# A change to a kernel

A Trainium2 kernel in Tile for eight cores. Each change is traced through the code before it is run; then its result is given, and at the end why.

## The inputs

From the reference program:

~~~python
D_MODEL = 1024
BATCH = 1
SEQ = 512
DEPTH = 1
GRID_W = 64
CTX_LEN = 256
EPS = 1e-6
N_MOD = 6
SGU_WIDTH = 1024
SGU_CHUNK = 128
SGU_GROUPS = 8
SGU_GROUP_DIM = SGU_WIDTH // SGU_GROUPS
GLA_HEADS = 4
GLA_KEY_DIM = D_MODEL // 2
GLA_VAL_DIM = D_MODEL
GLA_HEAD_K = GLA_KEY_DIM // GLA_HEADS
GLA_HEAD_V = GLA_VAL_DIM // GLA_HEADS
GLA_RANK = 16
GLA_GATE_NORMALIZER = 16.0
GLA_CHUNK = 64
D_FF = 2816
CONV_K = 3
IN_SPLITS = (SGU_WIDTH, SGU_WIDTH, GLA_KEY_DIM, GLA_VAL_DIM, D_MODEL, D_MODEL, GLA_KEY_DIM, GLA_VAL_DIM, 2 * GLA_RANK)
D_IN = sum(IN_SPLITS)
OFF_KVG = sum(IN_SPLITS[:6])
kernel_name = "hybrid_sgu_gla_convglu_prefix_dit"
_drawn_inputs = setup_float32
def setup_float32(seed: int = 0) -> dict:
    key = jax.random.key(0)
    ks = jax.random.split(key, 32)
    def nrm(k, shape, scale):
        return jax.random.normal(k, shape, jnp.float32) * scale
    def gain(k, shape):
        return 1.0 + nrm(k, shape, 0.1)
    D = D_MODEL
    return {
        "x": nrm(ks[0], (BATCH, SEQ, D), 1.0),
        "c": nrm(ks[1], (BATCH, D), 1.0),
        "ctx": nrm(ks[2], (BATCH, CTX_LEN, D), 1.0),
        "c_ctx": nrm(ks[3], (D,), 1.0),
        "w_ada": nrm(ks[4], (DEPTH, D, N_MOD * D), 0.5 * D ** -0.5),
        "b_ada": nrm(ks[5], (DEPTH, N_MOD * D), 0.01),
        "norm1_g": gain(ks[6], (DEPTH, D)),
        "norm2_g": gain(ks[7], (DEPTH, D)),
        "w_in": nrm(ks[8], (DEPTH, D, D_IN), D ** -0.5),
        "sgu_ln_g": gain(ks[9], (DEPTH, SGU_WIDTH)),
        "sgu_ln_b": nrm(ks[10], (DEPTH, SGU_WIDTH), 0.01),
        "sgu_w": nrm(ks[11], (DEPTH, SGU_GROUPS, SGU_CHUNK, SGU_CHUNK), 0.5 * SGU_CHUNK ** -0.5),
        "sgu_b": gain(ks[12], (DEPTH, SGU_GROUPS, SGU_CHUNK)),
        "gla_w2": nrm(ks[13], (DEPTH, 2, GLA_RANK, GLA_KEY_DIM), GLA_RANK ** -0.5),
        "gla_b2": nrm(ks[14], (DEPTH, 2, GLA_KEY_DIM), 0.1),
        "gla_norm_g": gain(ks[15], (DEPTH, GLA_VAL_DIM)),
        "w_br_a": nrm(ks[16], (DEPTH, SGU_WIDTH, D), SGU_WIDTH ** -0.5),
        "w_br_b": nrm(ks[17], (DEPTH, GLA_VAL_DIM, D), GLA_VAL_DIM ** -0.5),
        "w_o": nrm(ks[18], (DEPTH, D, D), D ** -0.5),
        "ffn_w_up": nrm(ks[19], (DEPTH, D, 2 * D_FF), D ** -0.5),
        "ffn_conv_w": nrm(ks[20], (DEPTH, CONV_K, CONV_K, D_FF), 1.0 / CONV_K),
        "ffn_conv_b": nrm(ks[21], (DEPTH, D_FF), 0.01),
        "ffn_w_down": nrm(ks[22], (DEPTH, D_FF, D), D_FF ** -0.5),
        "final_norm_g": gain(ks[23], (D,)),
    }
def setup_float32(seed=0):
    import zlib
    import numpy as np
    out = dict(_drawn_inputs(seed))
    spreads = {}
    factors = {'ctx': 4.032,
     'c_ctx': 6.136,
     'b_ada': 5.034,
     'sgu_ln_g': 8.0,
     'sgu_ln_b': 64.0,
     'sgu_b': 4.652,
     'gla_w2': 2.708,
     'gla_b2': 8.0,
     'gla_norm_g': 5.028,
     'ffn_conv_b': 31.983}
    for name, (base, spread) in spreads.items():
        noise = np.random.default_rng([zlib.crc32(name.encode()), seed]).standard_normal(out[name].shape)
        drawn = base * np.exp(spread * noise) if base else spread * noise
        out[name] = __import__('jax').numpy.asarray(drawn.astype(out[name].dtype))
    for name, factor in factors.items():
        out[name] = (out[name] * factor).astype(out[name].dtype)
    return out
def setup_inputs():
    return {k: jnp.asarray(v).astype(jnp.bfloat16) for k, v in setup_float32(0).items()}
~~~

## The kernel

This version passes the check below.

~~~python
from contextlib import ExitStack
from concourse import mybir
import concourse.bass as bass
BF = mybir.dt.bfloat16
F32 = mybir.dt.float32
I32 = mybir.dt.int32
AF = mybir.ActivationFunctionType
OP = mybir.AluOpType
AX = mybir.AxisListType
ET = mybir.EngineType
RG = [list(range(8))]
C8 = ("core_a", "core_b", "hbm")
EPS = 1e-6
PE0 = (7, 6, 0)
ALIAS = dict(th="hr0", gw="hr1", ca1="xs", ca2="xr", x1="junk", oall0="wba", oall1="wbb", h2r3="hc", h2r2="w_vs", h2r1="w_k", ca0="w_q", h2r0="hT", ysd0="hr0", ysd1="St", yrv0="wv", yrv1="hr1",
             x2="w_q", ge0="w_u", ge1="uT", x2q="kT", x2w="kd", ysd2="wg", yrv2="Eb", yrv3="Ei", ysd3="Ec")
def input_shard_spec():
    return {
        "x": (None, C8, None),
        "c": (None, C8),
        "ctx": (None, C8, None),
        "c_ctx": (C8,),
        "w_ada": (None, C8, None),
        "sgu_ln_g": (None, C8),
        "sgu_ln_b": (None, C8),
        "sgu_w": (None, C8, None, None),
        "sgu_b": (None, C8, None),
        "gla_w2": (None, "hbm", None, ("core_a", "core_b")),
        "gla_b2": (None, "hbm", ("core_a", "core_b")),
        "ffn_conv_w": (None, None, None, C8),
        "ffn_conv_b": (None, C8),
        "ffn_w_down": (None, C8, None),
    }
def kernel(tc, ins, outs):
    nc = tc.nc
    V, S, G, T = nc.vector, nc.scalar, nc.gpsimd, nc.tensor
    pid = nc.partition_id(engines=[ET.SP, ET.DVE])
    x, ctx = ins["x"], ins["ctx"]
    SYNC = mybir.DependencyInfo(mybir.DependencyClass.Sync, mybir.DependencyReason.DATA)
    with tc.sbuf_pool(name="sb", bufs=1) as sb, ExitStack() as es:
        es.enter_context(tc.manual_schedule(engines={ET.PE, ET.DVE, ET.Activation, ET.Pool}))
        pst = es.enter_context(ExitStack())
        pp = [pst.enter_context(tc.psum_pool(name="psA", bufs=4))]
        psv = pst.enter_context(ExitStack())
        pV = psv.enter_context(tc.psum_pool(name="psV", bufs=4))
        def psum(name, shape=(128, 512), dt=F32):
            return pp[0].tile(list(shape), dt, name=name, tag="ps")
        def t_(name, shape, dt=BF):
            return sb.tile(list(shape), dt, name=name, tag=ALIAS.get(name, name))
        class Exchange:
            def __init__(self, items):
                self.items = items
                self.cm = tc.collective(replica_groups=RG, shared_outs=[r for r, _, _ in items], sems=len(items))
                self.cc = self.cm.__enter__()
                self.sems, self.incs = list(self.cc.sems), []
            def send(self):
                r, s, k = self.items[len(self.incs)]
                pat = dict(rearrange="R P S F -> S P R F") if k == "a2a" else dict(repeat="R p f -> S p R f")
                self.incs.append(self.cc.remote_dma_broadcast_einops(r, s, remote_sem=self.sems[len(self.incs)], **pat))
            def close(self):
                while len(self.incs) < len(self.items):
                    self.send()
                for (r, _, _), m, i in zip(self.items, self.sems, self.incs):
                    self.cc.wait_inc(m, i, acquire=[r])
                self.cm.__exit__(None, None, None)
        def xch(items):
            Exchange(items).close()
        def newton(name, src, scale, shape, fill=lambda i: None):
            xx, y, t, w = [t_(f"{name}_{q}", shape, F32) for q in "xytw"]
            V.tensor_scalar(out=xx[:], in0=src, scalar1=scale, scalar2=EPS, op0=OP.mult, op1=OP.add)
            V.tensor_scalar(out=y[:].bitcast(I32), in0=xx[:].bitcast(I32), scalar1=-0.5, scalar2=1597463007.0, op0=OP.mult, op1=OP.add)
            fill(1)
            V.tensor_tensor(out=t[:], in0=y[:], in1=y[:], op=OP.mult)
            fill(2)
            V.tensor_tensor(out=w[:], in0=t[:], in1=xx[:], op=OP.mult)
            V.tensor_scalar(out=t[:], in0=w[:], scalar1=0.375, scalar2=-1.25, op0=OP.mult, op1=OP.add)
            V.tensor_tensor(out=w[:], in0=t[:], in1=w[:], op=OP.mult)
            V.scalar_tensor_tensor(out=y[:], in0=w[:], scalar=1.875, in1=y[:], op0=OP.add, op1=OP.mult)
            return y
        def rsqrt(name, src, n, shape):
            xx, y = t_(f"{name}_x", shape, F32), t_(f"{name}_y", shape, F32)
            V.tensor_scalar(out=xx[:], in0=src, scalar1=n * EPS, scalar2=None, op0=OP.add)
            G.tensor_tensor(out=y[:], in0=xx[:], in1=mhalf[0:shape[0], 0:shape[1]], op=OP.pow)
            return y
        lds = []
        def ld(out, in_, w=4, after=None):
            i = nc.sync.dma_start(out=out, in_=in_)
            if after is not None:
                tc.add_manual_dep(i.ins, after.ins.name, SYNC, reason="behind the row exchange")
            if w and len(lds) >= w:
                tc.add_manual_dep(i.ins, lds[-w].ins.name, SYNC, reason="load window")
            lds.append(i)
        xr = t_("xr", [96, 1024])
        cc2 = t_("cc2", [128, 2])
        vr = t_("vr", [56, 128])
        dum = t_("dum", [128, 1], F32)
        V.memset(dum[:], 0.0)
        mhalf = t_("mhalf", [128, 64], F32)
        V.memset(mhalf[:], -0.5)
        ld(xr[0:64, :], x[0])
        nc.scalar.dma_start(out=xr[64:96, :], in_=ctx[0])
        S.activation(dum[:], dum[:], AF.Tanh)
        nc.sync.dma_start(out=cc2[:, 0:1], in_=ins["c"].rearrange("o p -> p o"))
        nc.gpsimd.dma_start(out=cc2[:, 1:2], in_=ins["c_ctx"].rearrange("(p o) -> p o", o=1))
        wada = t_("wada", [128, 6144])
        ld(wada[:, 0:2048], ins["w_ada"][0][:, 0:2048], 0)
        win = ins["w_in"][0].rearrange("(k p) n -> p k n", p=128)
        wv = t_("wv", [128, 8, 272])
        ld(wv[:, :, 256:272], win[:, :, bass.ds((pid % 2) * 16 + 7168, 16)], 0)
        for h in range(2):
            ld(wv[:, 4 * h:4 * h + 4, 0:256], win[:, 4 * h:4 * h + 4, bass.ds((pid // 2) * 256 + 6144, 256)], 0)
        wk, wq, wu, wvs = [t_("w_" + n, [128, 8, 128]) for n in ("k", "q", "u", "vs")]
        h128 = (pid // 2) * 128
        w2 = t_("w2", [17, 128])
        nc.gpsimd.dma_start(out=vr[0:48, :], in_=ins["b_ada"].rearrange("o (r p) -> (o r) p", p=128))
        nc.gpsimd.dma_start(out=vr[48:56, :], in_=ins["norm1_g"].rearrange("o (r p) -> (o r) p", p=128))
        wg = t_("wg", [128, 8, 384])
        ident, ones, BD = [t_(n, [128, 128]) for n in ("ident", "ones", "BD")]
        mU, mL, mSU, mSL = [t_(n, [128, 128]) for n in ("mU", "mL", "mSU", "mSL")]
        V.memset(ones[:], 1.0)
        for m, op, c in ((ident, OP.is_equal, -1), (mU, OP.is_ge, 1), (mL, OP.is_ge, -1), (mSU, OP.is_gt, 1), (mSL, OP.is_gt, -1)):
            G.affine_select(out=m[:], in_=ones[:], pattern=[[c, 128]], compare_op=op, fill=0.0, base=0, channel_multiplier=-c)
        wu_zero = t_("wu_zero", [128, 512])
        V.memset(wu_zero[:], 0.0)
        fl8 = t_("fl8", [128, 8], F32)
        fl = t_("fl", [128, 2], F32)
        V.memset(fl8[:, 0::2], 0.0)
        V.memset(fl8[:, 1::2], 1.0)
        V.memset(BD[:], 0.0)
        V.memset(BD[0:64, 0:64], 1.0)
        V.memset(BD[64:128, 64:128], 1.0)
        gcol = t_("gcol", [128, 48], F32)
        V.memset(gcol[:, 8:32], 0.0)
        V.memset(gcol[:, 32:48], 0.5)
        V.tensor_copy(out=fl[:, 0:1], in_=fl8[:, bass.ds(pid, 1)])
        V.tensor_scalar(out=fl[:, 1:2], in0=fl[:, 0:1], scalar1=-1.0, scalar2=1.0, op0=OP.mult, op1=OP.add)
        vz = [t_(f"vz{i}", [128, 4, 256]) for i in range(2)]
        V.memset(vz[0][64:128], 0.0)
        V.memset(vz[1][0:64], 0.0)
        lrT = t_("lrT", [17, 6, 128])
        apad = [t_(f"apad{j}", [128, 10, 66]) for j in range(3)]
        TC = t_("TC", [128, 2, 128])
        tmp = t_("tmp", [128, 128])
        mc = t_("mc", [128, 2, 256])
        def blend(out, a, b):
            V.tensor_tensor(out=tmp[:], in0=b[:], in1=a[:], op=OP.subtract)
            V.scalar_tensor_tensor(out=out, in0=tmp[:], scalar=fl[:, 0:1], in1=a[:], op0=OP.mult, op1=OP.add)
        mS = t_("mS", [128, 1, 64])
        def masks():
            blend(TC[:, 0, :], mU, mL)
            V.tensor_tensor(out=TC[:, 0, :], in0=TC[:, 0, :], in1=BD[:], op=OP.mult)
            V.tensor_tensor(out=TC[:, 1, :], in0=BD[:], in1=TC[:, 0, :], op=OP.subtract)
        def masks_c():
            blend(mc[:, 0, 0:128], mSL, mSU)
            V.tensor_copy(out=mc[:, 1, 128:256], in_=mc[:, 0, 0:128])
            V.tensor_scalar(out=mc[:, 0, 128:256], in0=ones[:], scalar1=fl[:, 0:1], scalar2=None, op0=OP.mult)
            V.tensor_scalar(out=mc[:, 1, 0:128], in0=ones[:], scalar1=fl[:, 1:2], scalar2=None, op0=OP.mult)
            for h in (0, 64):
                V.tensor_copy(out=mS[h:h + 64, 0, :], in_=TC[h:h + 64, 0, h:h + 64])
        junk = t_("junk", [128, 1024])
        ss1 = t_("ss1", [96, 1], F32)
        S.activation(junk[0:96, :], xr[:], AF.Square, accum_out=ss1[:])
        sc_e = t_("sc_e", [128, 2], F32)
        S.activation(sc_e[:], cc2[:], AF.Tanh, scale=0.5)
        ad1 = t_("ad1", [128, 32], F32)
        ad1r = t_("ad1r", [128, 8, 32], F32)
        hs = t_("hs", [128, 2, 384])
        hr = [t_(f"hr{h}", [128, 8, 384]) for h in range(2)]
        X1 = Exchange([(ad1r[:], ad1[:], "ag"), (hr[0][:], hs[:, 0, :], "ag"), (hr[1][:], hs[:, 1, :], "ag")])
        rv = rsqrt("rv", ss1[:], 1024, [96, 1])
        V.tensor_scalar(out=sc_e[:], in0=sc_e[:], scalar1=0.5, scalar2=0.5, op0=OP.mult, op1=OP.add)
        scb = t_("scb", [128, 2])
        V.tensor_tensor(out=scb[:], in0=sc_e[:], in1=cc2[:], op=OP.mult)
        ad_p = psum("ad_p", [128, 16, 2])
        for j in range(16):
            T.matmul(ad_p[:, j, :], lhsT=wada[:, j * 128:(j + 1) * 128], rhs=scb[:], start=True, stop=True)
        xs = t_("xs", [96, 1024])
        xs_p = [psum(f"xs_p{h}", [128, 4, 64], BF) for h in range(2)]
        xc_p = [pV.tile([128, 4, 32], BF, name=f"xc_p{h}", tag="pv") for h in range(2)]
        for h in range(2):
            V.tensor_scalar(out=xs[:, h * 512:h * 512 + 512], in0=xr[:, h * 512:h * 512 + 512], scalar1=rv[:], scalar2=32.0, op0=OP.mult, op1=OP.mult)
            if h == 1:
                V.tensor_copy(out=ad1[:], in_=ad_p[:].rearrange("p a b -> p (a b)"))
            for k in range(4):
                T.transpose(xs_p[h][:, k, :], xs[0:64, (4 * h + k) * 128:(4 * h + k + 1) * 128], ident[0:64, 0:64])
            for k in range(4):
                T.transpose(xc_p[h][:, k, :], xs[64:96, (4 * h + k) * 128:(4 * h + k + 1) * 128], ident[64:96, 64:96])
        for h in range(2):
            V.tensor_copy(out=hs[:, h, 0:256].rearrange("p (k c) -> p k c", k=4), in_=xs_p[h][:])
            hcopy = S.copy(out=hs[:, h, 256:384].rearrange("p (k c) -> p k c", k=4), in_=xc_p[h][:])
        X1.close()
        nc.gpsimd.dma_start(out=w2[0:16, :], in_=ins["gla_w2"][0, 0])
        nc.gpsimd.dma_start(out=w2[16:17, :], in_=ins["gla_b2"][0])
        vr2 = t_("vr2", [26, 128])
        nc.gpsimd.dma_start(out=vr2[0:8, :], in_=ins["norm2_g"].rearrange("o (r p) -> (o r) p", p=128))
        nc.gpsimd.dma_start(out=vr2[8:16, :], in_=ins["final_norm_g"].rearrange("(r p) -> r p", p=128))
        nc.gpsimd.dma_start(out=vr2[16:24, :], in_=ins["gla_norm_g"].rearrange("o (r p) -> (o r) p", p=128))
        nc.gpsimd.dma_start(out=vr2[24:25, :], in_=ins["sgu_ln_g"][:, :])
        nc.gpsimd.dma_start(out=vr2[25:26, :], in_=ins["sgu_ln_b"][:, :])
        sw = t_("sw", [128, 128])
        nc.gpsimd.dma_start(out=sw[:], in_=ins["sgu_w"][0, 0])
        bB = t_("bB", [128, 128])
        nc.gpsimd.dma_start(out=bB[:], in_=ins["sgu_ln_b"][0].partition_broadcast(128))
        bsB = t_("bsB", [128, 128])
        nc.gpsimd.dma_start(out=bsB[:], in_=ins["sgu_b"][0, 0].partition_broadcast(128))
        cwr = t_("cwr", [10, 352])
        nc.gpsimd.dma_start(out=cwr[0:9, :], in_=ins["ffn_conv_w"][0].rearrange("a b c -> (a b) c"))
        nc.gpsimd.dma_start(out=cwr[9:10, :], in_=ins["ffn_conv_b"][:, :])
        for wt, base in ((wk, 5632), (wq, 2048), (wvs, 1024), (wu, 0)):
            off = (h128 if base in (2048, 5632) else pid * 128) + base
            for h in range(2):
                ld(wt[:, 4 * h:4 * h + 4], win[:, 4 * h:4 * h + 4, bass.ds(off, 128)], 3, hcopy)
        for k in range(0, 8, 2):
            ld(wg[:, k:k + 2], win[:, k:k + 2, bass.ds(pid * 384 + 2560, 384)])
        for h in range(4):
            ld(wada[:, 2048 + 1024 * h:3072 + 1024 * h], ins["w_ada"][0][:, 2048 + 1024 * h:3072 + 1024 * h])
        wba, wbb, wo = [t_(n, [128, 8, 1024]) for n in ("wba", "wbb", "wo")]
        wos = ins["w_o"][0].rearrange("(k p) n -> p k n", p=128)
        for wt, nm in ((wba, "w_br_a"), (wbb, "w_br_b")):
            src = ins[nm][0].rearrange("(k p) n -> p k n", p=128)
            for k in range(8):
                ld(wt[:, k], src[:, k])
        for k in range(4):
            ld(wo[:, k], wos[:, k])
        wup = t_("wup", [128, 8, 704])
        wdn = t_("wdn", [128, 3, 1024])
        def late_loads(after):
            for k in range(4, 8):
                ld(wo[:, k], wos[:, k], 3, after)
            wus = ins["ffn_w_up"][0].rearrange("(k p) n -> p k n", p=128)
            p352 = pid * 352
            for k in range(0, 8, 2):
                for a in range(2):
                    ld(wup[:, k:k + 2, 352 * a:352 * a + 352], wus[:, k:k + 2, bass.ds(p352 + 2816 * a, 352)])
            for j in range(3):
                n = 128 if j < 2 else 96
                ld(wdn[0:n, j], ins["ffn_w_down"][0][128 * j:128 * j + n])
        v1_p = psum("v1_p", [128, 56], BF)
        T.transpose(v1_p[:], vr[0:56, :], ident[0:56, 0:56])
        vT = t_("vT", [128, 82], F32)
        V.tensor_copy(out=vT[:, 0:56], in_=v1_p[:])
        bada, n1g, n2g, fng = vT[:, 0:48], vT[:, 48:56], vT[:, 56:64], vT[:, 64:72]
        glg, sgg = vT[:, 72:80], vT[:, 80:81]
        def warm(name, lhsT, n):
            p = psum(name)
            for _ in range(n):
                T.matmul(p[:], lhsT=lhsT, rhs=wu_zero[:], start=True, stop=True)
        warm("warm1", hs[:, 1, 0:128], 7)
        m1 = t_("m1", [128, 16, 2], F32)
        V.tensor_reduce(out=m1[:].rearrange("p a b -> p (a b)"), in_=ad1r[:].rearrange("p r f -> p f r"), axis=AX.X, op=OP.add)
        V.tensor_tensor(out=m1[:], in0=m1[:], in1=bada[:, 0:16].unsqueeze(2).to_broadcast([128, 16, 2]), op=OP.add)
        gs = t_("gs", [128, 8, 2], F32)
        V.scalar_tensor_tensor(out=gs[:], in0=m1[:, 8:16, :], scalar=1.0, in1=n1g.unsqueeze(2).to_broadcast([128, 8, 2]), op0=OP.add, op1=OP.mult)
        hT = t_("hT", [128, 8, 8, 64])
        hc = t_("hc", [128, 8, 8, 32])
        for k in range(8):
            src = hr[k // 4]
            j = k % 4
            V.tensor_scalar(out=hT[:, k], in0=src[:, :, j * 64:j * 64 + 64], scalar1=gs[:, k, 0:1], scalar2=m1[:, k, 0:1], op0=OP.mult, op1=OP.add)
            S.activation(hc[:, k], src[:, :, 256 + j * 32:288 + j * 32], AF.Identity, scale=gs[:, k, 1:2], bias=m1[:, k, 1:2])
        V.memset(lrT[:], 1.0)
        for j in range(3):
            V.memset(apad[j][:], 0.0)
        hTf = hT[:].rearrange("p k r c -> p k (r c)")
        hcf = hc[:].rearrange("p k r c -> p k (r c)")
        def rows(t, k):
            return hTf[:, k, t * 128:(t + 1) * 128] if t < 4 else hcf[:, k, (t - 4) * 128:(t - 3) * 128]
        def projT(name, w, rhs, n):
            p = psum(name)
            for k in range(8):
                T.matmul(p[:, 0:n], lhsT=w[:, k, :], rhs=rhs[:, k, :], start=(k == 0), stop=(k == 7))
            return p
        vcx = t_("vcx", [128, 2, 256])
        lr = t_("lr", [128, 6, 16])
        bigp = lambda name, shape: pV.tile(shape, F32, name=name, tag="pv")
        v_p = [bigp(f"v_p{t}", [128, 272])[:] for t in range(4)] + [psum(f"v_p{t}", [128, 272])[:] for t in (4, 5)]
        def val(t, ks):
            for k in ks:
                T.matmul(v_p[t], lhsT=rows(t, k), rhs=wv[:, k, :], start=(k == 0), stop=(k == 7))
        for k in range(7):
            for t in range(4):
                val(t, (k,))
        for t in range(4):
            val(t, (7,))
            V.tensor_copy(out=lr[:, t, :], in_=v_p[t][:, 256:272])
        for t in range(4):
            for i in range(2):
                V.tensor_copy(out=vz[i][64 * i:64 * i + 64, t, :], in_=v_p[t][64 * i:64 * i + 64, 0:256])
        for t in range(4, 6):
            val(t, range(8))
            S.copy(out=lr[:, t, :], in_=v_p[t][:, 256:272])
            S.copy(out=vcx[:, t - 4, :], in_=v_p[t][:, 0:256])
        masks()
        kT = t_("kT", [128, 8, 64])
        kTf = kT[:].rearrange("p n c -> p (n c)")
        kc = t_("kc", [128, 256])
        sp = t_("sp", [128, 6, 128])
        def lr_t(ts):
            p = psum(f"lr_p{ts[0]}", [16, len(ts), 128], BF)
            for i, t in enumerate(ts):
                T.transpose(p[:, i, :], lr[:, t, :], ident[:])
            S.copy(out=lrT[0:16, ts[0]:ts[-1] + 1, :], in_=p[:])
        def decay(ts):
            p = psum(f"z_p{ts[0]}", [128, len(ts), 128])
            for i, t in enumerate(ts):
                T.matmul(p[:, i, :], lhsT=lrT[:, t, :], rhs=w2[:], start=True, stop=True)
            S.activation(sp[:, ts[0]:ts[-1] + 1, :], p[:], AF.Softplus, scale=-1.0)
        lr_t(range(4))
        p = projT("k_p", wk, hTf, 512)
        V.tensor_copy(out=kTf, in_=p[:])
        lr_t(range(4, 6))
        decay(range(4))
        masks_c()
        p = projT("kc_p", wk, hcf, 256)
        V.tensor_copy(out=kc[:], in_=p[:, 0:256])
        decay(range(4, 6))
        mi_p = psum("mi_p", [128, 184], BF)
        v2_p, cw_p, swT_p = mi_p[:, 0:26], mi_p[:, 26:56].rearrange("p (j q) -> p j q", j=3), mi_p[:, 56:184]
        T.transpose(v2_p, vr2[:], ident[0:26, 0:26])
        cw = t_("cw", [128, 3, 10], F32)
        for j in range(3):
            n = 128 if j < 2 else 96
            T.transpose(cw_p[0:n, j, :], cwr[:, j * 128:j * 128 + n], ident[0:10, 0:10])
        T.transpose(swT_p, sw[:], ident[:])
        q_p, d_p = bigp("q_p", [128, 512])[:], bigp("d_p", [128, 264])
        b_p, c_p = bigp("b_p", [128, 4, 128]), bigp("c_p", [128, 4, 128])
        for t in range(4):
            T.matmul(c_p[:, t, :], lhsT=sp[:, t, :], rhs=TC[:, 1, :], start=True, stop=True)
        for t in range(4):
            T.matmul(b_p[:, t, :], lhsT=sp[:, t, :], rhs=TC[:, 0, :], start=True, stop=True)
        for t in range(2):
            T.matmul(d_p[:, 8:264], lhsT=sp[:, 4 + t, :], rhs=mc[:, t, :], start=(t == 0), stop=(t == 1))
        for t in range(4):
            T.matmul(d_p[:, 2 * t:2 * t + 2], lhsT=sp[:, t, :], rhs=BD[:, 0:128:64], start=True, stop=True)
        for k in range(8):
            T.matmul(q_p, lhsT=wq[:, k, :], rhs=hTf[:, k, :], start=(k == 0), stop=(k == 7))
        V.tensor_copy(out=vT[:, 56:82], in_=v2_p)
        V.tensor_copy(out=cw[:, 0:2, :], in_=cw_p[:, 0:2, :])
        V.tensor_copy(out=cw[0:96, 2, :], in_=cw_p[0:96, 2, :])
        swT = t_("swT", [128, 128])
        V.tensor_copy(out=swT[:], in_=swT_p)
        V.tensor_scalar(out=gcol[:, 0:8], in0=glg, scalar1=8.0, scalar2=None, op0=OP.mult)
        V.tensor_scalar(out=fng, in0=fng, scalar1=32.0, scalar2=None, op0=OP.mult)
        gsel = t_("gsel", [128, 6], F32)
        V.tensor_copy(out=gsel[:, 0:3], in_=gcol[:, bass.ds(pid * 3, 3)])
        V.tensor_copy(out=gsel[:, 3:6], in_=gcol[:, bass.ds(pid * 3 + 24, 3)])
        dg = [t_(f"dg{j}", [128, max(9 - PE0[j], 1), 128]) for j in range(3)]
        def diag(j):
            n = 128 if j < 2 else 96
            for q in range(PE0[j], 9):
                V.tensor_scalar(out=dg[j][0:n, q - PE0[j], 0:n], in0=ident[0:n, 0:n], scalar1=cw[0:n, j, q:q + 1], scalar2=None, op0=OP.mult)
        diag(0)
        diag(1)
        i16 = 1.0 / 16
        Eb, Ei, Ec = [t_(n, [128, 512]) for n in ("Eb", "Ei", "Ec")]
        dec = t_("dec", [128, 8], F32)
        Ex = t_("Ex", [128, 256])
        bf = b_p[:].rearrange("p t c -> p (t c)")
        S.activation(Ec[:], c_p[:].rearrange("p t c -> p (t c)"), AF.Exp, scale=-i16)
        S.activation(Ex[:], d_p[:, 8:264], AF.Exp, scale=-i16)
        S.activation(dec[:], d_p[:, 0:8], AF.Exp, scale=-i16)
        S.activation(Eb[:], bf, AF.Exp, scale=-i16)
        S.activation(Ei[:], bf, AF.Exp, scale=i16)
        qd, ki, kd = [t_(n, [128, 8, 64]) for n in ("qd", "ki", "kd")]
        kcd = t_("kcd", [128, 256])
        V.tensor_tensor(out=kd[:].rearrange("p n c -> p (n c)"), in0=kTf, in1=Ec[:], op=OP.mult)
        V.tensor_tensor(out=kcd[:], in0=kc[:], in1=Ex[:], op=OP.mult)
        ex_p = psum("ex_p", [128, 128])
        T.matmul(ex_p[:], lhsT=bB[:], rhs=swT[:], start=True, stop=True)
        extra = t_("extra", [128, 1, 128], F32)
        V.tensor_tensor(out=extra[:, 0, :], in0=ex_p[:], in1=bsB[:], op=OP.add)
        kp, kp2 = psum("kdr_p", [128, 4, 128], BF), psum("kcr_p", [128, 2, 128], BF)
        vs_p = []
        kdf = kd[:].rearrange("p n c -> p (n c)")
        for t in range(4):
            T.transpose(kp[:, t, :], kdf[:, t * 128:(t + 1) * 128], ident[:])
        for t in range(2):
            T.transpose(kp2[:, t, :], kcd[:, t * 128:(t + 1) * 128], ident[:])
        def vs_mm(ts):
            vs_p.append(psum(f"vs_p{ts[0]}", [128, 2, 128]))
            for t in ts:
                for k in range(8):
                    T.matmul(vs_p[-1][:, t % 2, :], lhsT=rows(t, k), rhs=wvs[:, k, :], start=(k == 0), stop=(k == 7))
        vs_mm(range(2))
        V.scalar_tensor_tensor(out=qd[:].rearrange("p n c -> p (n c)"), in0=q_p, scalar=128.0 ** -0.5, in1=Eb[:], op0=OP.mult, op1=OP.mult)
        kr = t_("kr", [128, 6, 128])
        V.tensor_copy(out=kr[:, 4:6], in_=kp2[:])
        V.tensor_copy(out=kr[:, 0:4], in_=kp[:])
        St = t_("St", [128, 8, 256])
        uc_p = psum("uc_p", [128, 256])
        for t in range(2):
            T.matmul(uc_p[:], lhsT=kr[:, 4 + t, :], rhs=vcx[:, t, :], start=(t == 0), stop=(t == 1))
        psv.close()
        pU = pst.enter_context(tc.psum_pool(name="psU", bufs=1, reuse_waits="tile"))
        U = pU.tile([128, 8, 256], F32, name="U", tag="U")
        for n in range(8):
            T.matmul(U[:, n, :], lhsT=kr[:, n // 2, :], rhs=vz[n % 2][:, n // 2, :], start=True, stop=True)
        vs_mm(range(2, 4))
        V.tensor_tensor(out=ki[:].rearrange("p n c -> p (n c)"), in0=kTf, in1=Ei[:], op=OP.mult)
        vsg = t_("vsg", [128, 4, 128])
        st = t_("st", [128, 8], F32)
        for i in range(4):
            S.activation(vsg[:, i, :], vs_p[i // 2][:, i % 2, :], AF.Gelu, accum_out=st[:, i:i + 1])
            S.activation(junk[:, 0:128], vsg[:, i, :], AF.Square, accum_out=st[:, 4 + i:5 + i])
        str_ = t_("str", [128, 8, 8], F32)
        xch([(str_[:], st[:], "ag")])
        u_p = projT("u_p", wu, hTf, 512)
        uT = t_("uT", [128, 512])
        S.activation(uT[:], u_p[:], AF.Gelu)
        sc_p = psum("sc_p", [128, 4, 64])
        for n in range(8):
            h = (n % 2) * 64
            T.matmul(sc_p[h:h + 64, n // 2, :], lhsT=ki[:, n, :], rhs=qd[:, n, :], start=True, stop=True)
        par = pid % 2
        slot = [par * (7 - t) + (1 - par) * t for t in range(8)]
        V.tensor_copy(out=St[:, bass.ds(slot[0], 1), :], in_=uc_p[:].unsqueeze(1))
        for t in range(7):
            s0, s1 = slot[t], slot[t + 1]
            V.scalar_tensor_tensor(out=St[:, bass.ds(s1, 1), :], in0=St[:, bass.ds(s0, 1), :], scalar=dec[:, bass.ds(s0, 1)],
                                   in1=U[:, bass.ds(s0, 1), :], op0=OP.mult, op1=OP.add)
        sm = t_("sm", [128, 4, 64])
        V.tensor_tensor(out=sm[:], in0=sc_p[:], in1=mS[:].to_broadcast([128, 4, 64]), op=OP.mult)
        gsd = t_("gsd", [128, 8, 3, 64])
        th, gw = t_("th", [128, 3, 512]), t_("gw", [128, 3, 512])
        def gate_mm(j, p, ks):
            for k in ks:
                T.matmul(p[:], lhsT=wg[:, k, j * 128:(j + 1) * 128], rhs=hTf[:, k, :], start=(k == 0), stop=(k == 7))
        def gate_act(j, p):
            S.activation(th[:, j, :], p[:], AF.Tanh, scale=0.5)
            S.activation(gw[:, j, :], p[:], AF.Identity, scale=gsel[:, j:j + 1], bias=gsel[:, 3 + j:4 + j])
        def gate_out(j):
            return V.scalar_tensor_tensor(out=gsd[:, :, j, :], in0=th[:, j, :].rearrange("p (r c) -> p r c", r=8), scalar=1.0,
                                   in1=gw[:, j, :].rearrange("p (r c) -> p r c", r=8), op0=OP.add, op1=OP.mult)
        f3 = lambda t: t[:].rearrange("p s a b -> p s (a b)")
        osd = t_("osd", [128, 8, 2, 64])
        orv = t_("orv", [128, 8, 2, 64])
        aT = t_("aT", [128, 8, 64])
        arv = t_("arv", [128, 8, 64])
        XA = Exchange([(f3(orv), f3(osd), "a2a"), (arv[:], aT[:], "a2a")])
        g_p0 = psum("g_p0")
        gate_mm(0, g_p0, range(4))
        for vt in range(2):
            op_ = psum(f"o_p{vt}", [128, 8, 64])
            vs_ = slice(vt * 128, vt * 128 + 128)
            for n in range(8):
                T.matmul(op_[:, n, :], lhsT=vz[n % 2][:, n // 2, vs_], rhs=sm[:, n // 2, :], start=True, stop=False)
                T.matmul(op_[:, n, :], lhsT=St[:, n, vs_], rhs=qd[:, n, :], start=False, stop=True)
            S.copy(out=osd[:, :, vt, :], in_=op_[:])
        XA.send()
        gate_mm(0, g_p0, range(4, 8))
        gate_act(0, g_p0)
        stt = t_("stt", [128, 8], F32)
        V.tensor_reduce(out=stt[:], in_=str_[:].rearrange("p r f -> p f r"), axis=AX.X, op=OP.add)
        V.tensor_scalar(out=stt[:], in0=stt[:], scalar1=1.0 / 1024, scalar2=None, op0=OP.mult)
        var = t_("var", [128, 4], F32)
        V.tensor_tensor(out=var[:], in0=stt[:, 0:4], in1=stt[:, 0:4], op=OP.mult)
        V.tensor_tensor(out=var[:], in0=stt[:, 4:8], in1=var[:], op=OP.subtract)
        rl = rsqrt("rl", var[:], 1, [128, 4])
        vh = t_("vh", [128, 4, 128])
        for t in range(4):
            V.tensor_scalar(out=vh[:, t, :], in0=vsg[:, t, :], scalar1=stt[:, t:t + 1], scalar2=rl[:, t:t + 1], op0=OP.subtract, op1=OP.mult)
        g_p1 = psum("g_p1")
        gate_mm(1, g_p1, range(4))
        s_p = psum("s_p", [128, 4, 128])
        for t in range(4):
            T.matmul(s_p[:, t, :], lhsT=vh[:, t, :], rhs=swT[:], start=True, stop=True)
        gate_mm(1, g_p1, range(4, 8))
        gate_act(1, g_p1)
        o8 = t_("o8", [128, 4, 2, 64])
        ov = orv[:].rearrange("p (h d) t c -> p h d t c", d=2)
        osq = t_("osq", [128, 4, 2, 64])
        sf = t_("sf", [128, 4, 128])
        V.scalar_tensor_tensor(out=sf[:], in0=s_p[:], scalar=sgg, in1=extra[:].to_broadcast([128, 4, 128]), op0=OP.mult, op1=OP.add)
        V.tensor_tensor(out=aT[:].rearrange("p r c -> p (r c)"), in0=sf[:].rearrange("p t c -> p (t c)"), in1=uT[:], op=OP.mult)
        XA.close()
        V.tensor_tensor(out=o8[:], in0=ov[:, :, 0], in1=ov[:, :, 1], op=OP.add)
        V.tensor_tensor(out=osq[:], in0=o8[:], in1=o8[:], op=OP.mult)
        gate_out(0)
        gate_out(1)
        pst.close()
        pp[0] = es.enter_context(tc.psum_pool(name="psC", bufs=8, reuse_waits="tile"))
        for i in range(4):
            psum(f"skip{i}")
        def gate_half(h):
            r4, sl = slice(4 * h, 4 * h + 4), slice(256 * h, 256 * h + 256)
            return V.scalar_tensor_tensor(out=gsd[:, r4, 2, :], in0=th[:, 2, sl].rearrange("p (r c) -> p r c", r=4), scalar=1.0,
                                          in1=gw[:, 2, sl].rearrange("p (r c) -> p r c", r=4), op0=OP.add, op1=OP.mult)
        g_p2 = [psum(f"g_p2{i}", [128, 256]) for i in range(2)]
        def g2_half(i):
            sl = slice(256 * i, 256 * i + 256)
            for k in range(8):
                T.matmul(g_p2[i][:], lhsT=wg[:, k, 256:384], rhs=hTf[:, k, sl], start=(k == 0), stop=(k == 7))
            S.activation(th[:, 2, sl], g_p2[i][:], AF.Tanh, scale=0.5)
            S.activation(gw[:, 2, sl], g_p2[i][:], AF.Identity, scale=gsel[:, 2:3], bias=gsel[:, 5:6])
        g2_half(0)
        g2_half(1)
        ssr_p = psum("ssr_p", [64, 4])
        for h in range(4):
            for t in range(2):
                T.matmul(ssr_p[:, h:h + 1], lhsT=osq[:, h, t, :], rhs=ones[:, 0:1], start=(t == 0), stop=(t == 1))
        xr_p = psum("xr_p", [128, 8, 64], BF)
        for k in range(8):
            T.transpose(xr_p[:, k, :], xr[0:64, k * 128:(k + 1) * 128], ident[0:64, 0:64])
        pA = psum("pA", [128, 8, 64])
        def own(p, w, r, ms=range(8), m0=0):
            for m in ms:
                for k in range(8):
                    T.matmul(p[:, m - m0, :], lhsT=w[:, k, m * 128:(m + 1) * 128], rhs=r[:, k, :], start=(k == 0), stop=(k == 7))
        ro = rsqrt("ro", ssr_p[:], 256, [64, 4])
        gate_half(0)
        late_loads(gate_half(1))
        grv = t_("grv", [128, 8, 3, 64])
        gates = grv[:].rearrange("p r t c -> p (r t) c")
        ad2 = t_("ad2", [128, 32], F32)
        ad2r = t_("ad2r", [128, 8, 32], F32)
        XG = Exchange([(f3(grv), f3(gsd), "a2a"), (ad2r[:], ad2[:], "ag")])
        XG.send()
        dro = t_("dro", [64, 4, 64])
        V.tensor_tensor(out=dro[:], in0=ident[0:64, 0:64].unsqueeze(1).to_broadcast([64, 4, 64]), in1=ro[:].unsqueeze(2).to_broadcast([64, 4, 64]), op=OP.mult)
        own(pA, wba, arv, range(2))
        ad2_p = psum("ad2_p", [128, 32])
        for j in range(32):
            T.matmul(ad2_p[:, j:j + 1], lhsT=wada[:, 2048 + j * 128:2048 + (j + 1) * 128], rhs=scb[:, 0:1], start=True, stop=True)
        S.copy(out=ad2[:], in_=ad2_p[:])
        own(pA, wba, arv, range(2, 3))
        rb_p = psum("rb_p", [128, 4, 1, 64])
        T.matmul(rb_p[:].rearrange("p h o c -> p (h o c)"), lhsT=ones[0:64, :], rhs=dro[:].rearrange("p h c -> p (h c)"), start=True, stop=True)
        own(pA, wba, arv, range(3, 8))
        XG.close()
        og = t_("og", [128, 4, 2, 64])
        V.tensor_tensor(out=og[:], in0=o8[:], in1=rb_p[:].to_broadcast([128, 4, 2, 64]), op=OP.mult)
        xT = t_("xT", [128, 8, 64])
        S.copy(out=xT[:], in_=xr_p[:])
        on = t_("on", [128, 8, 64])
        V.tensor_tensor(out=on[:], in0=og[:].rearrange("p h t c -> p (h t) c"), in1=gates[:, 0:8], op=OP.mult)
        tA, mg = t_("tA", [128, 8, 64]), t_("mg", [128, 8, 64])
        V.tensor_tensor(out=tA[:], in0=pA[:], in1=gates[:, 8:16], op=OP.mult)
        M3 = ((0, 3), (3, 6), (6, 8))
        for i, (a, b) in enumerate(M3):
            sl = slice(a, b)
            pB = psum(f"pB{i}", [128, b - a, 64])
            own(pB, wbb, on, range(a, b), a)
            V.tensor_tensor(out=mg[:, sl], in0=pB[:], in1=gates[:, 16 + a:16 + b], op=OP.mult)
            V.tensor_tensor(out=mg[:, sl], in0=mg[:, sl], in1=tA[:, sl], op=OP.add)
        m2 = t_("m2", [128, 32], F32)
        V.tensor_reduce(out=m2[:], in_=ad2r[:].rearrange("p r f -> p f r"), axis=AX.X, op=OP.add)
        V.tensor_tensor(out=m2[:], in0=m2[:], in1=bada[:, 16:48], op=OP.add)
        g1, sh2, sc2, g2 = [m2[:, 8 * i:8 * i + 8] for i in range(4)]
        gs2 = t_("gs2", [128, 8], F32)
        ones32 = t_("ones32", [64, 128], F32)
        V.memset(ones32[:], 32.0)
        V.scalar_tensor_tensor(out=gs2[:], in0=sc2, scalar=1.0, in1=n2g, op0=OP.add, op1=OP.mult)
        x1 = t_("x1", [128, 8, 64], F32)
        x1g = t_("x1g", [128, 8, 64])
        n2q = t_("n2q", [128, 8, 64])
        n2p = psum("n2p", [64, 1])
        HP = ((0, 1), (1, 3), (3, 5), (5, 8))
        h2 = [t_(f"h2{i}", [128, b - a, 64]) for i, (a, b) in enumerate(HP)]
        h2r = [t_(f"h2r{i}", [128, 8, (b - a) * 64]) for i, (a, b) in enumerate(HP)]
        for a, b in M3:
            sl, w = slice(a, b), b - a
            pY = psum(f"pY{a}", [128, w, 64])
            own(pY, wo, mg, range(a, b), a)
            for m in range(a, b):
                V.scalar_tensor_tensor(out=x1[:, m], in0=pY[:, m - a], scalar=g1[:, m:m + 1], in1=xT[:, m], op0=OP.mult, op1=OP.add)
            S.activation(n2q[:, sl], x1[:, sl], AF.Square)
            for m in range(a, b):
                S.activation(x1g[:, m], x1[:, m], AF.Copy, scale=gs2[:, m:m + 1])
        for k in range(8):
            T.matmul(n2p[:], lhsT=n2q[:, k, :], rhs=ones[:, 0:1], start=(k == 0), stop=(k == 7))
        warm("warm2", ident[:], 5)
        rn = rsqrt("rn", n2p[:], 1024, [64, 1])
        drn = t_("drn", [64, 64], F32)
        V.tensor_scalar(out=drn[:], in0=ident[0:64, 0:64], scalar1=rn[:], scalar2=None, op0=OP.mult)
        rn2 = psum("rn2", [128, 64])
        T.matmul(rn2[:], lhsT=ones32[:], rhs=drn[:], start=True, stop=True)
        warm("warm4", ident[:], 4)
        for i, (a, b) in enumerate(HP):
            V.tensor_tensor(out=h2[i][:], in0=x1g[:, a:b], in1=rn2[:].unsqueeze(1).to_broadcast([128, b - a, 64]), op=OP.mult)
            V.tensor_tensor(out=h2[i][:], in0=h2[i][:], in1=sh2[:, a:b].unsqueeze(2).to_broadcast([128, b - a, 64]), op=OP.add)
        f2 = lambda t: t[:].rearrange("p k c -> p (k c)")
        xch([(h2r[i][:], f2(h2[i]), "ag") for i in range(4)])
        diag(2)
        h2v = [h2r[i][:].rearrange("p r (k c) -> p k r c", c=64) for i in range(4)]
        gsn = t_("gsn", [128, 3, 512])
        late, up = [], {}
        def up_mm(j, i):
            n = 128 if j < 2 else 96
            k0, k1 = HP[i]
            for a, p in enumerate(up[j]):
                for k in range(k0, k1):
                    T.matmul(p[0:n, :], lhsT=wup[:, k, 352 * a + j * 128:352 * a + j * 128 + n], rhs=h2v[i][:, k - k0], start=(k == 0), stop=(k == 7))
        def flush():
            while late:
                late.pop(0)()
        for j in range(3):
            n = 128 if j < 2 else 96
            if j == 0:
                up[0] = psum("up_a0"), psum("up_v0")
                up_mm(0, 0)
                up[1] = psum("up_a1"), psum("up_v1")
                up_mm(1, 0)
            elif j == 2:
                up[2] = psum("up_a2"), psum("up_v2")
                up_mm(2, 0)
            for i in range(1, 4):
                up_mm(j, i)
            pa, pv = up[j]
            S.copy(out=apad[j][0:n, 1:9, 1:65], in_=pa[0:n, :].rearrange("p (r c) -> p r c", r=8))
            tap = lambda q: apad[j][0:n, q // 3:q // 3 + 8, q % 3:q % 3 + 64]
            if PE0[j] < 9:
                pc = psum(f"cv{j}")
                for q in range(PE0[j], 9):
                    T.matmul(pc[0:n, :], lhsT=dg[j][0:n, q - PE0[j], 0:n], rhs=tap(q), start=(q == PE0[j]), stop=(q == 8))
            if PE0[j]:
                ca = t_(f"ca{j}", [128, 8, 64], F32)
                V.tensor_scalar(out=ca[0:n], in0=tap(0), scalar1=cw[0:n, j, 0:1], scalar2=None, op0=OP.mult)
                for q in range(1, PE0[j]):
                    V.scalar_tensor_tensor(out=ca[0:n], in0=tap(q), scalar=cw[0:n, j, q:q + 1], in1=ca[0:n], op0=OP.mult, op1=OP.add)
                    if q == 2:
                        flush()
                if PE0[j] < 9:
                    V.tensor_tensor(out=ca[0:n], in0=ca[0:n], in1=pc[0:n, :].rearrange("p (r c) -> p r c", r=8), op=OP.add)
                conv = ca[0:n].rearrange("p r c -> p (r c)")
            else:
                conv = pc[0:n, :]
            if not PE0[j]:
                flush()
            def mulv(j=j, n=n, pv=pv, conv=conv):
                ge = t_(f"ge{j}", [128, 512])
                S.activation(ge[0:n, :], conv, AF.Gelu, bias=cw[0:n, j, 9:10])
                V.tensor_tensor(out=gsn[0:n, j, :], in0=pv[0:n, :], in1=ge[0:n, :], op=OP.mult)
            late.append(mulv)
        flush()
        PC = ((0, 4), (4, 6), (6, 7), (7, 8))
        ysd = [t_(f"ysd{i}", [128, 8, b - a, 64]) for i, (a, b) in enumerate(PC)]
        yrv = [t_(f"yrv{i}", [128, 8, (b - a) * 64]) for i, (a, b) in enumerate(PC)]
        XY = Exchange([(yrv[i][:], f3(ysd[i]), "a2a") for i in range(len(PC))])
        for i, (a, b) in enumerate(PC):
            hv = 2 if i == 3 else 1
            r = 8 // hv
            dn = {(m, h): psum(f"dn{m}{h}", [128, r, 64]) for m in range(a, b) for h in range(hv)}
            for j, (m, h) in [(j, d) for j in range(2) for d in dn] + [(2, d) for d in dn]:
                n = 128 if j < 2 else 96
                T.matmul(dn[m, h][:].rearrange("p r c -> p (r c)"), lhsT=wdn[0:n, j, m * 128:(m + 1) * 128],
                         rhs=gsn[0:n, j, h * 256:h * 256 + r * 64], start=(j == 0), stop=(j == 2))
            for (m, h), p in dn.items():
                o = ysd[i][:, h * 4:h * 4 + r, m - a, :]
                if (m + h) % 2 == (i == 3):
                    S.activation(o, p[:], AF.Copy, scale=g2[:, m:m + 1])
                else:
                    V.tensor_scalar(out=o, in0=p[:], scalar1=g2[:, m:m + 1], scalar2=None, op0=OP.mult)
            XY.send()
        XY.close()
        x2 = t_("x2", [128, 8, 64], F32)
        x2q, x2w = t_("x2q", [128, 8, 64]), t_("x2w", [128, 8, 64])
        of_p = [psum(f"of_p{h}", [64, 4, 128], BF) for h in range(2)]
        fs_p = psum("fs_p", [64, 1])
        def fin(a, b):
            for k in range(a, b):
                if k == 7:
                    T.matmul(fs_p[:], lhsT=x2q[:, k, :], rhs=ones[:, 0:1], start=False, stop=True)
                T.transpose(of_p[k // 4][:, k % 4, :], x2w[:, k, :], ident[:])
                if k < 7:
                    T.matmul(fs_p[:], lhsT=x2q[:, k, :], rhs=ones[:, 0:1], start=(k == 0), stop=False)
        for i, (a, b) in enumerate(PC):
            sl, w = slice(a, b), b - a
            p2 = psum(f"p2{i}", [128, w, 64])
            for r in range(8):
                T.matmul(p2[:].rearrange("p m c -> p (m c)"), lhsT=ident[:], rhs=yrv[i][:, r, :], start=(r == 0), stop=(r == 7))
            V.tensor_tensor(out=x2[:, sl], in0=p2[:], in1=x1[:, sl], op=OP.add)
            S.activation(x2q[:, sl], x2[:, sl], AF.Square)
            V.tensor_tensor(out=x2w[:, sl], in0=x2[:, sl], in1=fng[:, sl].unsqueeze(2).to_broadcast([128, w, 64]), op=OP.mult)
        fin(0, 8)
        rf = rsqrt("rf", fs_p[:], 1024, [64, 1])
        ofr = [t_(f"ofr{h}", [64, 512]) for h in range(2)]
        oall = [t_(f"oall{h}", [64, 8, 512]) for h in range(2)]
        ofv = [of_p[h][:].rearrange("p k c -> p (k c)") for h in range(2)]
        V.tensor_scalar(out=ofr[0][:], in0=ofv[0], scalar1=rf[:], scalar2=None, op0=OP.mult)
        S.activation(ofr[1][:], ofv[1], AF.Copy, scale=rf[:])
        xch([(oall[h][:], ofr[h][:], "ag") for h in range(2)])
        ov_ = outs[0][0].rearrange("(r p) f -> p r f", p=64)
        for h in range(2):
            nc.sync.dma_start(out=ov_[:, :, h * 512:h * 512 + 512], in_=oall[h][:])
~~~

## The check

Each version is built for the chip and then run in the instruction-level simulator with its race detector on. The run must end, and the outputs must be finite and agree with the reference within bounds. A version can fail by a data race, a semaphore race, a deadlock, NaN or inf, wrong values, a read of memory that it has not written, or a refusal by the build. The simulator fills memory that was never written with NaN and refuses most reads of bytes that still belong to an earlier tile. Tile gives a tile its slot at its first write; tiles of one tag take their slots in the order in which the code first writes them, while other ready work may be reordered; a deadlock over slots is found when the kernel is built.

## Change 1, to the kernel above

~~~diff
--- before.py
+++ after.py
@@ -1,6 +1,8 @@
 from contextlib import ExitStack
 from concourse import mybir
 import concourse.bass as bass
+from concourse.libnrt import PhysicalAddress, physical_to_logical_core_id
+from concourse.replica_groups import get_dma_mask_from_physical
 BF = mybir.dt.bfloat16
 F32 = mybir.dt.float32
 I32 = mybir.dt.int32
@@ -12,7 +14,7 @@
 C8 = ("core_a", "core_b", "hbm")
 EPS = 1e-6
 PE0 = (7, 6, 0)
-ALIAS = dict(th="hr0", gw="hr1", ca1="xs", ca2="xr", x1="junk", oall0="wba", oall1="wbb", h2r3="hc", h2r2="w_vs", h2r1="w_k", ca0="w_q", h2r0="hT", ysd0="hr0", ysd1="St", yrv0="wv", yrv1="hr1",
+ALIAS = dict(th="hr0", gw="hr1", ca1="xs", ca2="xr", x1="junk", oall="wba", ofr="wbb", h2r3="hc", h2r2="w_vs", h2r1="w_k", ca0="w_q", h2r0="hT", ysd0="hr0", ysd1="St", yrv0="wv", yrv1="hr1",
              x2="w_q", ge0="w_u", ge1="uT", x2q="kT", x2w="kd", ysd2="wg", yrv2="Eb", yrv3="Ei", ysd3="Ec")
 def input_shard_spec():
     return {
@@ -564,17 +566,16 @@
             for m in range(a, b):
                 V.scalar_tensor_tensor(out=x1[:, m], in0=pY[:, m - a], scalar=g1[:, m:m + 1], in1=xT[:, m], op0=OP.mult, op1=OP.add)
             S.activation(n2q[:, sl], x1[:, sl], AF.Square)
-            for m in range(a, b):
-                S.activation(x1g[:, m], x1[:, m], AF.Copy, scale=gs2[:, m:m + 1])
         for k in range(8):
             T.matmul(n2p[:], lhsT=n2q[:, k, :], rhs=ones[:, 0:1], start=(k == 0), stop=(k == 7))
-        warm("warm2", ident[:], 5)
+        warm("warm2", ident[:], 4)
         rn = rsqrt("rn", n2p[:], 1024, [64, 1])
+        V.tensor_tensor(out=x1g[:], in0=x1[:], in1=gs2[:].unsqueeze(2).to_broadcast([128, 8, 64]), op=OP.mult)
         drn = t_("drn", [64, 64], F32)
         V.tensor_scalar(out=drn[:], in0=ident[0:64, 0:64], scalar1=rn[:], scalar2=None, op0=OP.mult)
         rn2 = psum("rn2", [128, 64])
         T.matmul(rn2[:], lhsT=ones32[:], rhs=drn[:], start=True, stop=True)
-        warm("warm4", ident[:], 4)
+        warm("warm4", ident[:], 6)
         for i, (a, b) in enumerate(HP):
             V.tensor_tensor(out=h2[i][:], in0=x1g[:, a:b], in1=rn2[:].unsqueeze(1).to_broadcast([128, b - a, 64]), op=OP.mult)
             V.tensor_tensor(out=h2[i][:], in0=h2[i][:], in1=sh2[:, a:b].unsqueeze(2).to_broadcast([128, b - a, 64]), op=OP.add)
@@ -663,6 +664,8 @@
                 T.transpose(of_p[k // 4][:, k % 4, :], x2w[:, k, :], ident[:])
                 if k < 7:
                     T.matmul(fs_p[:], lhsT=x2q[:, k, :], rhs=ones[:, 0:1], start=(k == 0), stop=False)
+        def weigh(a, b):
+            V.tensor_tensor(out=x2w[:, a:b], in0=x2[:, a:b], in1=fng[:, a:b].unsqueeze(2).to_broadcast([128, b - a, 64]), op=OP.mult)
         for i, (a, b) in enumerate(PC):
             sl, w = slice(a, b), b - a
             p2 = psum(f"p2{i}", [128, w, 64])
@@ -670,15 +673,31 @@
                 T.matmul(p2[:].rearrange("p m c -> p (m c)"), lhsT=ident[:], rhs=yrv[i][:, r, :], start=(r == 0), stop=(r == 7))
             V.tensor_tensor(out=x2[:, sl], in0=p2[:], in1=x1[:, sl], op=OP.add)
             S.activation(x2q[:, sl], x2[:, sl], AF.Square)
-            V.tensor_tensor(out=x2w[:, sl], in0=x2[:, sl], in1=fng[:, sl].unsqueeze(2).to_broadcast([128, w, 64]), op=OP.mult)
+            if i:
+                weigh(*PC[i - 1])
+        weigh(*PC[-1])
         fin(0, 8)
         rf = rsqrt("rf", fs_p[:], 1024, [64, 1])
-        ofr = [t_(f"ofr{h}", [64, 512]) for h in range(2)]
-        oall = [t_(f"oall{h}", [64, 8, 512]) for h in range(2)]
-        ofv = [of_p[h][:].rearrange("p k c -> p (k c)") for h in range(2)]
-        V.tensor_scalar(out=ofr[0][:], in0=ofv[0], scalar1=rf[:], scalar2=None, op0=OP.mult)
-        S.activation(ofr[1][:], ofv[1], AF.Copy, scale=rf[:])
-        xch([(oall[h][:], ofr[h][:], "ag") for h in range(2)])
+        ofr = t_("ofr", [64, 1024])
+        oall = t_("oall", [64, 8, 1024])
+        for h, e in enumerate((V, S)):
+            hs_ = slice(512 * h, 512 * h + 512)
+            if e is V:
+                V.tensor_scalar(out=ofr[:, hs_], in0=of_p[h][:].rearrange("p k c -> p (k c)"), scalar1=rf[:], scalar2=None, op0=OP.mult)
+            else:
+                S.activation(ofr[:, hs_], of_p[h][:].rearrange("p k c -> p (k c)"), AF.Copy, scale=rf[:])
+        with tc.collective(replica_groups=RG, shared_outs=[oall[:]], sems=1) as cc:
+            for arm in tc.SwitchCoreId([ET.Pool]):
+                r = arm.logical % 8
+                phys = next(p for p in range(128) if physical_to_logical_core_id(p, arm.node_id_4) == arm.logical - r)
+                pa = PhysicalAddress.from_phys(phys, node_id=arm.node_id_4)
+                free = get_dma_mask_from_physical(int(arm) % 128, phys)
+                mask = sum(1 << e for e in [e for e in range(16) if free >> e & 1][:8])
+                cc.remote_dma(oall[:, r, :], ofr[:], remote_sem=cc.sems[0], pid=pa.pnc, routing_id=pa.rid, dma_engine_mask=mask)
+                if r == 0:
+                    cc.wait_inc(cc.sems[0], 64, acquire=[oall[:]])
         ov_ = outs[0][0].rearrange("(r p) f -> p r f", p=64)
-        for h in range(2):
-            nc.sync.dma_start(out=ov_[:, :, h * 512:h * 512 + 512], in_=oall[h][:])
+        for arm in tc.SwitchCoreId([ET.SP, ET.Activation]):
+            if arm.logical % 8 == 0:
+                nc.sync.dma_start(out=ov_[:, 0:4], in_=oall[:, 0:4])
+                nc.scalar.dma_start(out=ov_[:, 4:8], in_=oall[:, 4:8])
~~~

### Trace

1. The hunks in order.
- Imports: `PhysicalAddress`, `physical_to_logical_core_id`, `get_dma_mask_from_physical`.
- `ALIAS`: `oall0`/`oall1` become one `oall` on tag `wba`; `ofr` goes on tag `wbb`.
- Norm 2: eight scalar-engine copies into `x1g` become one `V.tensor_tensor` after `rn`; `warm2` goes 5 to 4 and `warm4` 4 to 6.
- Tail: `weigh` writes `x2w` one piece later than before.
- Output: `ofr` is [64,1024] and `oall` is [64,8,1024]. The two all-gathers become one collective with one semaphore; each core issues one `remote_dma` to the rank 0 core, and only that core's arm has the `wait_inc` for 64, and only that core stores, through two queues.

2. Space and tags. `wba` is [128,8,1024] bf16, 16384 bytes per partition; `oall` takes 8*1024*2 = 16384. `ofr` takes 2048 bytes in the 16384 of `wbb`. The two separate `ofr0`/`ofr1` slots of 1024 bytes each go away. Nothing grows. Tag order: `wba` is first written by the loads and `oall` much later; likewise `wbb` then `ofr`. `oall0` and `oall1` have no uses left in the new text.

3. Does `x1g` have all its bytes before its readers? The loop over M3 = (0,3), (3,6), (6,8) writes `x1[:, m]` on the vector engine for m = 0..7. The new instruction reads `x1[:]` and `gs2[:]`, both fp32 in SBUF starting at partition 0, and writes bf16 `x1g`. `gs2` is written before the loop. The readers, `V.tensor_tensor(out=h2[i][:], in0=x1g[:, a:b], ...)`, follow on the same engine. The Trainium skill's VectorE page says that a same-engine read after write still needs a semaphore; these are tile accesses outside any critical section, so Tile records the dependency and emits the wait. The broadcast `[128,8] -> [128,8,64]` matches the shapes. The suspicion closes.

4. Neighbours of that instruction. `rn` is a vector add followed by a Pool `pow`. The new multiply sits between those and `drn`, which needs `rn`. The multiply needs neither Pool's result nor `drn`, so there is no circular wait. `x1g` and `x1` are distinct tags (`x1` on `junk`). The `n2q` Square remains on the scalar engine and reads `x1` only.

5. Warm counts. `warm` takes one PSUM tile whatever n is, so 4 and 6 change only the number of complete start/stop matmuls into that tile. PSUM slot order in psC is unaltered.

6. `weigh` by hand, with PC = (0,4), (4,6), (6,7), (7,8). i = 0: no weigh. i = 1: `weigh(0,4)`. i = 2: `weigh(4,6)`. i = 3: `weigh(6,7)`. After the loop: `weigh(7,8)`. All eight columns are written before `fin(0, 8)` transposes `x2w[:, k, :]`, k = 0..7. `x2[:, a:b]` of the earlier piece was written on the vector engine an iteration before. The first write of `x2w` to tag `kd` moves later, after the old tenant's transposes, so the slot is free. Every index is covered.

7. `ofr` halves. h = 0: vector writes columns 0..511 from `of_p[0]`; h = 1: scalar writes 512..1023 from `of_p[1]`. The two PSUM tiles occupy distinct banks, so vector and scalar do not meet in a bank. The shape of the view is [64,512] in both cases. `hs_` does not overwrite `hs`. `remote_dma(..., ofr[:])` reads both halves, so Tile orders it behind both writers.

8. Remote write destinations. Rank r writes `oall[:, r, :]` on the core whose logical id is `arm.logical - r`. r = 0 writes row block 0 on itself, r = 3 block 3, r = 7 block 7: eight disjoint blocks cover the tile. The old output rearrangement `(r p) f -> p r f` put block r at rows 64r..64r+63, and the same view `ov_` is kept. The order agrees provided logical order within the group equals the rank order used by the exchanges; with RG = [0..7] the printed lines support that.

9. May a sender land before the leader's `wba` slot is free? `oall` is declared in `shared_outs=[oall[:]]` of a collective over the same group, the mechanism through which `Exchange` declares its receive tiles, also on reused tags such as `wbb` and `hT`. The last reader of `wba` on the leader, `own(pA, wba, arv, range(3, 8))`, precedes several later exchanges. The leader cannot have supplied its part of those (XY sends, for instance) without having passed that read, since its `pA` feeds `tA`, `mg`, `x1` and `h2`. The reuse is covered.

10. Semaphore value. The mask keeps the first 8 set bits of `free`. The Trainium skill's DMA page says each participating engine posts +1 as its data lands, while a local hardware DMA's sequencer posts the rest up to 16. Is the remote count 8 or 16 per sender? With eight engines posting to the remote semaphore, 8 senders give 64, equal to `wait_inc(cc.sems[0], 64, ...)`. With 16 per sender the total would be 128, and 64 could be met early; with fewer than eight engines in a mask the wait would never be met. `remote_dma`'s increment is not printed. The cap of eight and the literal 64 agree exactly, since 64 = 8*8.

11. Does one semaphore for eight senders admit a partial match? The wait asks for the full sum, so no subset of senders reaches it. The self-send counts as one of the eight. Cores 1 to 7 receive no data and their arms have no `wait_inc` for 64; none reuses `ofr` or `oall` afterwards.

12. Final store. The leader's SP queue stores blocks 0..3 and the activation queue blocks 4..7; the DRAM ranges are disjoint. Both read `oall` after the Pool wait that acquires `oall[:]`, and Tile makes that cross-engine edge. Cores 1 to 7 no longer write `outs`. The kernel before the change had every core store the full result; whether the check reads all copies or rank 0's is not in the printed lines.

13. Weighing. The norm, weigh and tile changes close by value and by order. The riskiest new access is the leader's read of `oall` after eight remote writes, closed by `cc.wait_inc(cc.sems[0], 64, acquire=[oall[:]])` with eight engines per sender. Two residual risks remain: the unprinted increment of `remote_dma`, and the unwritten outputs on seven cores. No printed line shows a fault, so the forecast is a pass.

Verdict before the run: it passes the check (chance of passing: 72 in 100).

### Result

The version passed the check.

## Why change 1 passed

A near version read memory that it had not written, or went out of bounds:

~~~text
concourse.bass_interp.WorkerFailure: Worker process crashed during simulation: 2 (exit code 1), 4 (exit code 1), 5 (exit code 1), 6 (exit code 1), 7 (exit code 1), 8 (exit code 1)
Worker 2 raised RuntimeError: Attempt to read data for sbuf tensor oall_1404 (id: 158) accessed memory that's potentially conflicting with
- wba_278 (line 51, id: 57)
(The other workers' errors are in this exception's `raised`, and on stderr.)
~~~

From that version to this one:

~~~diff
--- before.py
+++ after.py
@@ -698,4 +698,6 @@
                     cc.wait_inc(cc.sems[0], 64, acquire=[oall[:]])
         ov_ = outs[0][0].rearrange("(r p) f -> p r f", p=64)
-        nc.sync.dma_start(out=ov_[:, 0:4], in_=oall[:, 0:4])
-        nc.scalar.dma_start(out=ov_[:, 4:8], in_=oall[:, 4:8])
+        for arm in tc.SwitchCoreId([ET.SP, ET.Activation]):
+            if arm.logical % 8 == 0:
+                nc.sync.dma_start(out=ov_[:, 0:4], in_=oall[:, 0:4])
+                nc.scalar.dma_start(out=ov_[:, 4:8], in_=oall[:, 4:8])
~~~

The place most likely to break is the output store. `cc.remote_dma(oall[:, r, :], ofr[:], ...)` always targets the group's first core, so on the other seven `oall`, placed on tag `wba`, receives no bytes. Any read of it there meets the earlier tenant. The line that prevents this is `if arm.logical % 8 == 0:` around both `dma_start` reads.

The near version issued those two stores on every core. Its message shows it: worker 2's read of `oall_1404` conflicts with `wba_278`, and the crash list is 2 and 4 to 8. Worker 1, likely the leader, is absent; worker 3 is absent too, for a reason the message does not give.

On the first core the eight senders write `oall[:, r, :]` for r = 0 to 7, all of the tile. `cc.wait_inc(cc.sems[0], 64, acquire=[oall[:]])` makes that core's later reads of `oall`, the two stores included, wait for 64. The wait executes nothing itself; the dependent stores carry it.

The deciding rule, that the simulator refuses most reads of bytes that still belong to an earlier tile, on each core by itself, comes from the check's text and the message.

On a chip. No chip run of this version is shown, and a pass in the simulator leaves that open.

The trace in hindsight. Step 12 held the deciding fact, that only the leader reads `oall`, but discussed who writes `outs` and never tested what a read on cores 1 to 7 would find; step 13 credits only the wait. Step 12's "after the Pool wait that acquires `oall[:]`" is false: by default no Pool wait executes; the stores themselves wait for 64. Step 10 rested on the unprinted increment of `remote_dma`; its 8*8 = 64 fits the pass, and the run settles that 64 is reached. Step 12's doubt about unwritten outputs on seven cores is settled for this check: it passes. Step 9's order argument holds: XY data depends on `pA`.

To carry over. When an all-gather becomes a gather to one core, check that every later read of the destination tile is confined to that core, since the others' slot still holds the old tenant.
